# A change to a kernel

A Trainium2 kernel in Tile. Each change is traced through the code before it is run; then its result is given, and at the end why.

## The inputs

From the reference program:

~~~python
D_MODEL = 1024
BATCH = 1
SEQ = 512
DEPTH = 1
DEC_BATCH = 1
DEC_SEQ = 64
PAST_LEN = 256
CHUNK = 64
ML_HEADS = 4
ML_DHEAD = D_MODEL // ML_HEADS
ML_WIDTH = ML_HEADS * ML_DHEAD
CONV_W = 4
ATT_HEADS = 16
ATT_DHEAD = D_MODEL // ATT_HEADS
ATT_WIDTH = ATT_HEADS * ATT_DHEAD
BAND_CHUNKS = 8
MAX_REL = 128
D_FF = ((8 * D_MODEL) // 3 + 127) // 128 * 128
ALPHA = (2.0 * DEPTH) ** 0.25
BETA = (8.0 * DEPTH) ** -0.25
LN_EPS = 1e-5
NEG_INF = -1e30
SEG_SIZES = (ML_WIDTH,) * 4 + (ML_HEADS,) * 2 + (ATT_WIDTH,) * 3 + (D_MODEL,) * 2
SPLIT_IDX = [int(s) for s in np.cumsum(SEG_SIZES)[:-1]]
IN_WIDTH = int(sum(SEG_SIZES))
kernel_name = 'hybrid_streaming_mlstm_bandattn_step'
~~~

The reference program's inputs, by name, type and shape:

~~~text
x_prompt: float32 [1, 512, 1024]
x_sample: float32 [1, 64, 1024]
state_ml_conv: float32 [1, 1, 3, 2048]
state_ml_C: float32 [1, 1, 4, 256, 256]
state_ml_n: float32 [1, 1, 4, 256]
state_ml_m: float32 [1, 1, 4]
cache_att_k: float32 [1, 1, 256, 16, 64]
cache_att_v: float32 [1, 1, 256, 16, 64]
w_in: float32 [1, 1024, 9224]
b_ml_i: float32 [1, 4]
b_ml_f: float32 [1, 4]
ml_conv_w: float32 [1, 4, 2048]
ml_conv_b: float32 [1, 2048]
ml_norm_g: float32 [1, 1024]
att_rel_bias: float32 [1, 16, 257]
w_ml_proj: float32 [1, 1024, 1024]
w_att_proj: float32 [1, 1024, 1024]
w_out: float32 [1, 1024, 1024]
ffn1_w_gu: float32 [1, 1024, 5632]
ffn1_w_down: float32 [1, 2816, 1024]
ffn2_w_gu: float32 [1, 1024, 5632]
ffn2_w_down: float32 [1, 2816, 1024]
ln1_g: float32 [1, 1024]
ln1_b: float32 [1, 1024]
ln2_g: float32 [1, 1024]
ln2_b: float32 [1, 1024]
ln3_g: float32 [1, 1024]
ln3_b: float32 [1, 1024]
~~~

## The kernel

This version passes the check below. Parts that the changes do not touch are left out, as marked.

~~~python
import heapq
from collections import deque
from contextlib import ExitStack, nullcontext
import concourse.bass as bass
import concourse.tile as tile
from concourse import mybir
from concourse.masks import make_identity
from concourse._compat import with_exitstack
F32 = mybir.dt.float32
F32R = mybir.dt.float32r
I32 = mybir.dt.int32
AF = mybir.ActivationFunctionType
ALU = mybir.AluOpType
PSUM = bass.MemoryType.PSUM
P = 128
NP_ = 512
NS = 64
T = NP_ + NS
D = 1024
KT = D // P
FF = 2816
FT = FF // P
# ... lines 23 to 26 left out
ALPHA = 2.0 ** 0.25
EPS = 1e-5
# ... lines 29 to 35 left out
class Order:
# ... lines 37 to 46 left out
    def pop(self):
        t, _, fn = heapq.heappop(self.heap)
        self.now = max(self.now, t)
        fn()
    def tick(self):
        while self.heap and self.heap[0][0] <= self.now and self.ready <= self.now:
            t = self.now
            self.pop()
# ... lines 55 to 60 left out
    def force(self, cond):
        while not cond():
            if self.heap:
                self.pop()
            elif next(self.bg[0][1], self) is self:
                self.bg.popleft()
    def drain(self):
        while self.heap:
            self.pop()
@with_exitstack
def tile_layer(ctx: ExitStack, tc: tile.TileContext, ins, outs):
    nc = tc.nc
    PE, ACT, DVE, POOL, SP = nc.tensor, nc.scalar, nc.vector, nc.gpsimd, nc.sync
# ... lines 74 to 78 left out
    wpool = ctx.enter_context(tc.tile_pool(name="wpool", bufs=2))
    slots = ctx.enter_context(tc.tile_pool(name="slots", bufs=24))
# ... lines 81 to 90 left out
    def nm(s):
        uid[0] += 1
        return f"{s}_{uid[0]}"
    def slot(dt, pool=None, tag="s", **kw):
        return (pool or slots).tile([P, T], dt, tag=tag, name=nm(tag), **kw)
# ... lines 96 to 112 left out
    def transpose(out, in_, idn):
        PE.transpose(out, in_, idn)
        od.now += 110
    def act(out, in_, func=AF.Copy, **kw):
        return ACT.activation(out, in_, func, **kw)
    def tt(out, a, b, op, eng=None):
        return (eng or DVE).tensor_tensor(out, a, b, op=op)
    def stt(out, a, s, b, op0, op1):
        return DVE.scalar_tensor_tensor(out=out, in0=a, scalar=s, in1=b, op0=op0, op1=op1)
    def ts(out, a, s1, s2, op0, op1=None, eng=None):
        kw = {} if op1 is None else {"op1": op1}
        return (eng or DVE).tensor_scalar(out=out, in0=a, scalar1=s1, scalar2=s2, op0=op0, **kw)
    def pround(out, in_):
        return ts(out, in_, 1.0, 0.0, ALU.mult, ALU.add, eng=POOL)
    def blank(out, like, behind=None):
        with tc.issue_after(behind.ins) if behind is not None else nullcontext():
            ts(out, like, 0.0, 0.0, ALU.mult, ALU.add, eng=POOL)
    NWB = 4
    HOT = 300
    WARM = 8
    LAST = {1: 5, 2: 5}
# ... lines 134 to 140 stand in the diff
        | {("ap", j) for j in range(KT)} | {("gu2", 1, 1)}
    FILL = ((), (), (), (60, 61, 62))
    EARLY = [("gu2", 0, 0), ("gu2", 0, 1), ("gu2", 1, 0)]
    EARLY1 = []
    GR = 2150
    L_MEAN, L_STATS, L_SUMS, L_SPREAD = 300, 1440, 1300, 2300
    L_JOINT = 3200
    plan = []
    wst = {"dma": 0, "conv": 0, "taken": 0, "used": 0, "stop": 0}
    raws, parts = {}, {}
    k0a, added = [], {}
    class Stays:
        def __init__(self, tiles):
            self.tiles = tiles
        def __getitem__(self, key):
            a = key[1].start
            return self.tiles[a // 512][:, a % 512:a % 512 + P]
    class Pieces(Stays):
        def __getitem__(self, key):
            a, b = key[1].start, key[1].stop
            return self.tiles[a // 512][:, a % 512:a % 512 + b - a]
    def stay(c, raw):
        n = plan[c][1].shape[1]
        pieces = []
        for a in range(0, n, 512):
            m = min(512, n - a)
            hi, lo = stay_room.pop(0)()
            act(hi[:, :m], raw[:, a:a + m])
            tt(lo[:, :m], raw[:, a:a + m], f(hi[:, :m]), ALU.subtract)
            pieces.append((hi, lo))
        parts[c] = kept[plan[c][0]] = tuple(Stays(t) for t in zip(*pieces))
    stay_room = []
    def add_lo(lo, hi, src):
        act(lo, f(hi), scale=-1.0)
        return POOL.dma_start(lo, src, accum_op=ALU.add)
    def early(pool, key, group):
        c = [k for k, _ in plan].index(key)
        raw = wpool.tile([P, 1024], F32, tag="wr", name=nm("wr"), bufs=2)
        SP.dma_start(raw, plan[c][1])
        hi, lo = parts[c] = tuple(pool.tile([P, 1024], F32R, tag=t, name=nm(t), bufs=len(group)) for t in ("eh", "el"))
        act(hi, raw)
        add_lo(lo, hi, plan[c][1])
    ds = {}
    def split_ds(c):
        name, j, what = plan[c][0]
        hi = wpool.tile([P, 1024], F32R, tag="wh", name=nm("wh"), bufs=NWB)
        lo = wpool.tile([P, 1024], F32R, tag="wl", name=nm("wl"), bufs=NWB)
        if c in raws:
            ds["a" if what == "a" else "u"] = raws.pop(c)
        r1, r2 = ds.get("a"), ds.get("u")
        def put(a, t, behind=None):
            n = t.shape[1]
            ds["hi"] = act(hi[:, a:a + n], t)
# ... lines 194 to 200 stand in the diff
                q = ds["q"] = [room() for _ in range(2)]
                ds["r"] = [room() for _ in range(2)] if j else [q[1]] * 2
                for i in range(2):
                    tt(q[i], (r1[:, 512:], r2[:, :512])[i], r2[:, 512:], ALU.add)
                for i in range(2):
                    put(512 * i, q[i])
            elif what == "t":
                q = ds.pop("q")[1]
                for i, r in enumerate(ds.pop("r")):
                    tt(r, q, r1[:, 512 * (1 - i):512 * (2 - i)], ALU.add)
                    q = r
                    put(512 * i, r)
                del ds["a"]
            else:
                put(0, ds.pop("u")[:, :512])
        elif what == "t":
            q = ds["q"] = ds["room"]()
            tt(q, r2[:, :512], r2[:, 512:], ALU.add)
            tt(r2[:, 512:], r1[:, 512:], r2[:, 512:], ALU.add)
            for i in range(2):
                r = r1[:, 512 * (1 - i):512 * (2 - i)]
                tt(r, q, r, ALU.add)
                q = r
                put(512 * i, r)
            ds["t", j] = ds["hi"]
        elif what == "u":
            put(0, r2[:, 512:])
# ... lines 228 to 234 stand in the diff
    def pump(limit=2):
        while True:
            c = wst["conv"]
            if wst["dma"] < len(plan) and plan[wst["dma"]][0] in EARLY + EARLY1:
                wst["dma"] += 1
                continue
            if c < len(plan) and plan[c][0] in EARLY + EARLY1:
                if c not in parts:
                    return
                wst["conv"] += 1
                continue
            if wst["dma"] < min(len(plan), c + 2):
                i = wst["dma"]
                if plan[i][0][0][:2] == "ds" and plan[i][0][2] in ("tb" if plan[i][0][0] == "dsap" else "ub"):
# ... lines 249 to 256 stand in the diff
                    raws[i] = wpool.tile([P, 1024], F32, tag="wr", name=nm("wr"), bufs=2)
                    wst["load"] = SP.dma_start(raws[i][:, :src.shape[1]], src)
                wst["dma"] += 1
                continue
            if c < wst["stop"] and plan[c][0][0][:2] == "ds" and plan[c][0][2] == "b" and plan[c][0][0] != "dsap" and not ds.get("go"):
                return
            if c < wst["stop"] and plan[c][0][0][:2] == "ds" and c < wst["taken"] + 4 and wst["used"] < NWB:
                split_ds(c)
                wst["used"] += 1
                wst["conv"] += 1
                continue
            if c < wst["stop"] and plan[c][0][0][:2] != "ds" and c < wst["taken"] + limit and wst["used"] < NWB:
                raw = raws.pop(c)
                n = plan[c][1].shape[1]
                if plan[c][0] in STAY:
                    stay(c, raw)
                    wst["conv"] += 1
                    continue
                hi = wpool.tile([P, 1024], F32R, tag="wh", name=nm("wh"), bufs=NWB)
                if plan[c][0] == "if":
                    r3 = raw[:, :n].rearrange("p (k c) -> p k c", c=64)
                    h3 = hi.rearrange("p (k c) -> p k c", c=P)
                    act(h3[:, :, 0:64], r3)
                    tt(h3[:, :, 64:128], r3, f(h3[:, :, 0:64]), ALU.subtract)
                    parts[c] = (hi, None)
                else:
                    lo = wpool.tile([P, 1024], F32R, tag="wl", name=nm("wl"), bufs=NWB)
                    step = n if plan[c][0] not in PIECES else 512
                    for a in range(0, n, step):
                        step = min(step, n - a)
                        front = k0a[0] if plan[c][0] == ("in", 42) else wst["sq"] if plan[c][0] == ("in", 48) else None
                        with tc.issue_after(front.ins) if front is not None else nullcontext():
                            act(hi[:, a:a + step], raw[:, a:a + step])
                        if plan[c][0] in ADDED:
                            added[plan[c][0]] = add_lo(lo[:, :n], hi[:, :n], plan[c][1])
                            continue
                        before = wst.pop("behind", None)
                        with tc.issue_after(before.ins) if before is not None else nullcontext():
                            wst["lo"] = tt(lo[:, a:a + step], raw[:, a:a + step], f(hi[:, a:a + step]), ALU.subtract)
                    parts[c] = (hi, lo)
                wst["used"] += 1
                wst["conv"] += 1
                continue
            return
    def take(key):
        c = wst["taken"]
        assert plan[c][0] == key, (plan[c][0], key)
        wst["taken"] += 1
        if wst["conv"] <= c:
# ... lines 306 to 309 left out
    def done(c):
        del parts[c]
        wst["used"] -= plan[c][0] not in EARLY + EARLY1 and plan[c][0] not in STAY
# ... lines 313 to 327 left out
    def gemm(tiles, xs, cbs, passes=NORMAL, tags=None):
        ids = {}
        pss = {}
        last = {}
        for p, (tl, _) in enumerate(passes):
            for t in tl:
                last[t] = p
        for p, (tl, hl) in enumerate(passes):
            nch = len(tiles[tl[0]])
            for c in range(nch):
# ... lines 338 to 359 left out
                for t in tl:
                    if last[t] == p and not isinstance(ids[t, c], tuple):
# ... lines 362 to 365 left out
    def joined(keys, xs, cbs):
        pss = {(t, hf): bank("mm" if t == 0 else "aux")[:, :HALVES[hf][1]] for t in range(2) for hf in range(2)}
        last = len(DC) - 1
        for c, ts_ in [(c, (0, 1)) for c in range(last)] + [(last, (0,)), (last, (1,))]:
            ids = {t: take(keys[t][c]) for t in ts_}
            k0, nk = DC[c]
            for i in range(nk):
                ww = slice(i * P, (i + 1) * P)
                st, sp = k0 + i == 0, c == last and i == nk - 1
# ... lines 375 to 377 left out
                        xh, xl = xs.get(k0 + i, hf)
                        mm(pss[t, hf], wh[:, ww], hs(xh, hf), st, False)
                        mm(pss[t, hf], wh[:, ww], hs(xl, hf), False, False)
                        mm(pss[t, hf], wl[:, ww], hs(xh, hf), False, sp)
                        od.tick()
            for t in ts_:
                done(ids[t])
                if c == last:
                    for hf in range(2):
                        cbs[t](hf, pss[t, hf])
    def one(key):
        return [[(key, (0, KT))]]
    w_in = ins["w_in"]
    DC = ((0, 8), (8, 8), (16, 6))
    DS = (2, 4, 6)
    DL = 6
    CF = {5: (2,), 6: (0, 2), 7: (0, 2)}
    stops = []
    def plan_ffn(n):
        for j in range(CL[n]):
            for e in range(2):
# ... lines 399 to 405 stand in the diff
        for j, c, *again in order:
            if str(c)[0] in "atub":
                g = 1 - len(c) // 2
                k = f"ds{n}" if g else f"dsf{n}"
                plan.append(((k, j, c[0]), ins[f"w_dn{n}"][j + (c[0] == "t")][:, g * KT * P:(g + 1) * KT * P] if c[0] in "at" else None))
                continue
            k0, nk = DC[c]
            plan.append(((f"dn{n}", j, c, *again), ins[f"w_dn{n}"][j][:, k0 * P:(k0 + nk) * P]))
        stops.append(len(plan))
    def plan_in(cols_):
        for c in cols_:
            plan.append((("in", c), w_in[c]))
    plan_ffn(1)
    plan_in((48, 40, 32))
    plan.append(("if", ins["w_if"]))
    plan_in((59,))
    stops.append(len(plan))
    for j in range(1, KT):
        plan_in((*((49,) if j == 1 else ()), 40 + j, 32 + j))
    plan_in((*range(64, 70), 58))
    for j in range(0, KT, 2):
        a, b = ins["w_ap"][j], ins["w_ap"][j + 1]
        plan += [(("dsap", j, x), w) for x, w in (("a", a), ("u", b), ("b", b[:, :512]), ("t", None))]
# ... lines 429 to 431 left out
    plan += [(("mp", j), ins["w_mp"][j]) for j in range(KT)]
    plan += [(("o", j), ins["w_o"][j]) for j in range(KT)]
    plan_ffn(2)
    stops.append(len(plan))
    wst["stop"] = stops[0]
    X = Act([(slot(F32R), slot(F32R)) for _ in range(KT)])
# ... lines 438 to 440 left out
    xr = [slot(F32) for _ in range(KT)]
    for c in range(3):
        parts[c] = tuple(wpool.tile([P, 1024], F32R, tag=t, name=nm(t), bufs=NWB) for t in ("wh", "wl"))
    wst["dma"] = wst["conv"] = wst["used"] = 3
# ... lines 445 to 448 left out
    for k0 in range(0, KT, 2):
# ... lines 450 to 455 left out
        SP.dma_start(w0[:, 1, ww], ins["w_gu1"][FT, :, ww])
# ... lines 457 to 463 left out
    POOL.memset(one_, 1.0)
# ... lines 465 to 468 left out
    POOL.memset(mhalf, -0.5)
    ones_d = const.tile([P, P], F32, name="ones_d")
    POOL.memset(ones_d, 1.0 / D)
    onec = const.tile([P, 1], F32, name="onec")
    POOL.memset(onec, 1.0 / D)
# ... lines 474 to 476 left out
    for _ in range(WARM):
        PE.matmul(idle[:, 0:P], one_, one_, start=True, stop=True)
    def split_x(hf, k):
        hi, lo = X.p[k]
        a = ACT.activation(hs(hi, hf), hs(xr[k], hf), AF.Copy)
        wst["behind"] = tt(hs(lo, hf), hs(xr[k], hf), hs(f(hi), hf), ALU.subtract)
        return a
    prev = None
    for k0 in range(0, KT, 2):
        ww = slice(k0 * P, (k0 + 2) * P)
        for c in (0, 1, 2):
            hi, lo = parts[c]
            with tc.issue_after(prev.ins) if prev is not None else nullcontext():
                prev = ACT.activation(hi[:, ww], w0[:, c, ww], AF.Copy)
            tt(lo[:, ww], w0[:, c, ww], f(hi)[:, ww], ALU.subtract)
            if c < 2:
                with tc.issue_after(prev.ins):
                    prev = split_x(0, k0 + c)
    for k in range(KT):
        split_x(1, k)
    with tc.issue_after(prev.ins):
        act(ones_r, one_, scale=1.0 / P)
    first.close()
    def rsqrt_cols(pool, v, n, tag):
        y = pool.tile([P, n], F32, tag=tag, name=nm(tag))
        return y, POOL.tensor_tensor(y, v, mhalf[:, :n], op=ALU.pow)
    class Norm:
        def __init__(self, xs, scale, eps, gi, final=None, keep=False, away=None):
# ... lines 505 to 507 left out
            lp = self.lp = self.stack.enter_context(tc.tile_pool(name=nm("ln"), bufs=1, reuse_waits="tile"))
# ... lines 509 to 536 left out
        def collect(self, j, hf, ps):
# ... lines 538 to 547 left out
            else:
# ... lines 549 to 554 left out
                if j < KT - 1 and (self.away is None or j + 1 not in DS):
# ... lines 556 to 561 left out
        def take(self, j, cc, ps, op, last=False):
            d = self.d[j][:, cc]
            self.taken = tt(d, d, ps, op)
            if last:
# ... lines 566 to 571 left out
        def shift(self, hf, dh):
# ... lines 573 to 584 left out
            if self.away is not None and hf == 1:
                for j in range(2, DL):
                    later(600 if j < 4 else 12000, lambda j=j: self.whole(j))
        def moments(self, j, hf, dh):
# ... lines 589 to 595 left out
            last = tt(s2, s2, sq, ALU.add)
            if j == KT - 1 and self.away is not None:
                wst["behind"] = last
# ... lines 599 to 605 left out
        def stats(self, hf):
# ... lines 607 to 611 left out
            with tc.high_priority(offset=HOT):
# ... lines 613 to 615 left out
                if not hf and self.gi != 1:
                    wst["sq"] = square
                    stops.pop(0)
                    wst["stop"] = stops[0]
# ... lines 620 to 642 left out
        def rows(self):
            self.gb = [slot(F32)[:, :512] for _ in range(4)]
            for i, t in enumerate(self.gb):
                with tc.issue_after(wst["load"].ins):
                    SP.dma_start(t, ins["ln3"][:, i * 512:(i + 1) * 512])
        def turned(self, hf, dh, sq):
# ... lines 649 to 662 left out
            with tc.high_priority(offset=HOT):
                m = self.lp.tile([P, 3], F32, tag="m2", name=nm("m"), bufs=2)
                act(m[:, :nb], st[:, 0:nb])
                rs, _ = self.rsqrt(hf, st)
            z = {}
            for q in range(2):
                for b in range(nb):
                    z[b, q] = slot(F32)[:, :512]
                    last = stt(z[b, q], pts[b, q], m[:, b:b + 1], self.gb[q], ALU.subtract, ALU.mult)
            with tc.issue_after(last.ins):
# ... lines 673 to 686 left out
        def apply(self, j, hf, rb):
# ... lines 688 to 695 left out
            if self.final is None:
# ... lines 697 to 699 left out
                if self.keep:
                    with tc.issue_after(self.rounded.ins) if self.rounded is not None else nullcontext():
# ... lines 702 to 720 left out
    class Combos:
# ... lines 722 to 724 left out
        def tile(self):
            self.n += 1
            return slot(F32R, self.pool, "tx", bufs=self.nx) if self.n <= self.nx else slot(F32R)
        @hot(70)
        def put(self, n, i, ka, kb, room, behind=None):
            t, hi, lo = self.sums[2 * i + n], room(), room()
            act(hi, t)
            if n and i < 3:
                add_lo(lo, hi, t)
            else:
                with tc.issue_after(behind.ins) if behind is not None else nullcontext():
                    self.lo = tt(lo, t, f(hi), ALU.subtract)
            a, b = slice(0, HT_), slice(HT_, T)
            d = self.b.setdefault(i, {})
            d[ka], d[kb] = (hi[:, a], lo[:, a]), (hi[:, b], lo[:, b])
        def add(self, i):
            r1, r2 = self.raw[4 + i], self.raw[i]
            a, b = slice(0, HT_), slice(HT_, T)
            u, v = self.sums[2 * i], self.sums[2 * i + 1]
            tt(u[:, a], r1[:, a], r1[:, b], ALU.subtract)
            stt(v[:, a], u[:, a], -1.0, r2[:, b], ALU.mult, ALU.subtract)
            tt(u[:, b], r2[:, b], r1[:, b], ALU.subtract)
            return stt(v[:, b], v[:, a], -1.0, r2[:, a], ALU.mult, ALU.subtract)
        @hot(80)
        def make(self, middle):
            a, b = slice(0, HT_), slice(HT_, T)
            after = None
            for n, (ka, kb) in ((1, ("t2", "t4")), (0, ("t1", "t3"))):
                for i in range(4):
                    t, hi, lo = self.sums[2 * i + n], self.tile(), self.tile()
                    with tc.issue_after(after.ins) if after is not None else nullcontext():
                        last = ACT.activation(hi, t, AF.Copy)
                        if n or i < 2:
                            add_lo(lo, hi, t)
# ... lines 759 to 762 left out
                if n:
                    with tc.issue_after(last.ins):
                        after = middle()
# ... lines 766 to 771 left out
    def seven(name, j, blocks, X, Y, Z, step, own=False):
        ids = {}
        def product(ps, what, half, xk, start, stop):
            for w in "aubt" if name == "dsap" else "atub":
# ... lines 776 to 785 left out
        own = own or name == "dsap"
        product(X, "a", 1, "b11", True, False)
        ds["x1"] = step(1)
        ds["go"] = True
# ... lines 790 to 805 left out
    class Inner(Combos):
        def __init__(self, xs, raw):
            super().__init__(xs, raw, {})
        def tile(self):
            return slot(F32R)
        def part(self, i):
# ... lines 812 to 815 left out
            for n, (ka, kb) in ((1, ("t2", "t4")), (0, ("t1", "t3"))):
                t, hi, lo = self.sums.pop(2 * i + n), self.tile(), self.tile()
                act(hi, t)
                add_lo(lo, hi, t)
# ... lines 820 to 825 left out
    class Units:
# ... lines 827 to 833 left out
        def load(self, j):
# ... lines 835 to 839 left out
        def parts(self, src, small=False):
# ... lines 841 to 844 left out
                hi, lo = (wpool.tile([P, 1024], F32R, tag=t, name=nm(t), bufs=NWB) for t in ("wh", "wl"))
            self.last = ACT.activation(hi, src, AF.Copy)
            self.lo = tt(lo, src, f(hi), ALU.subtract)
            return [(hi[:, a:a + 512], lo[:, a:a + 512]) for a in range(0, n, 512)]
        @hot(30)
        def lead(self, j, pool=None):
# ... lines 851 to 853 left out
            add_lo(lo, hi, self.srcs[j][0])
            self.p[j] = {k: (hi[:, a:a + 512], lo[:, a:a + 512]) for k, a in (("a12", 0), ("a11", 512))}
        @hot(30)
        def prep(self, j, what):
# ... lines 858 to 872 left out
            elif what == "u":
                p["s3"], p["s1"] = self.parts(self.ws.pop(j)[0].rearrange("p a c -> p (a c)"))
# ... lines 875 to 877 left out
            return getattr(self, "last", None)
        def product(self, ps, j, wk, xk, start, last):
            wh, wl = self.p[j].pop(wk)
            for i in range(4):
                ww = slice(i * P, (i + 1) * P)
                xh, xl = self.x.b[i][xk]
                for a, b, lst in ((wh, xh, False), (wh, xl, False), (wl, xh, i == 3)):
                    mm(ps, a[:, ww], b, start and i == 0 and a is wh and b is xh, lst and last,
# ... lines 886 to 902 left out
        def run(self, tail):
            cur = ahead = None
            for j in self.js + [None]:
# ... lines 906 to 918 left out
                if j == self.js[0]:
                    with tc.issue_after((self.first or self.lo).ins):
                        after = self.prep(j, "u")
                    with tc.issue_after((self.last_sum or after).ins):
                        self.prep(j, "b")
                    ahead = self.begin(j + 1, "aux")
                with tc.issue_after(self.lo.ins):
# ... lines 926 to 945 left out
        def finish(self, u):
# ... lines 947 to 952 left out
            self.load(j + 3)
# ... lines 954 to 957 left out
    class GateUp(Units):
        def __init__(self, n, j0, hr, pool, wp, combos):
            w = ins[f"w_gu{n}"]
            super().__init__([(w[j], w[FT + j]) for j in range(FT)], j0, pool, wp, combos)
            self.hr = hr
        def outputs(self, u):
            h = u["h"] = self.hr.tile([P, T], F32, tag="h", name=nm("h"), bufs=FT + 1)
# ... lines 965 to 974 left out
    class Columns(Units):
# ... lines 976 to 978 left out
        def outputs(self, u):
            u["o"] = [slot(F32, self.out, "st", bufs=8) for _ in range(2)]
# ... lines 981 to 990 left out
    class Hidden(Act):
        def __init__(self, raw, pools):
            super().__init__()
            self.raw, self.pools, self.prev = raw, pools, (None, None)
        def upto(self, k):
            while len(self.p) <= min(k, FT - 1):
                j = len(self.p)
                pool, tag, n = self.pools[(j >= NH0) + (j >= NH1) + (j >= FT // 2)]
                hi, lo = (pool.tile([P, T], F32R, tag=tag, name=nm(tag), bufs=n) for _ in range(2))
                a, b = self.prev
                with tc.issue_after(a.ins) if j else nullcontext():
                    a = ACT.activation(hi, self.raw[j], AF.Copy)
                with tc.issue_after(b.ins) if j else nullcontext():
                    b = tt(lo, self.raw[j], f(hi), ALU.subtract)
                self.prev = a, b
                self.p.append((hi, lo))
        def get(self, k, hf):
            self.upto(k + 4)
            return self.p[k]
    def down_plain(n, t, hp, tile_banks, cs=(2,)):
        for c in cs:
            id_ = take((f"dn{n}", t, c))
# ... lines 1013 to 1023 left out
    def down_unit(name, n, j, blocks, ln, hp, before=False, after=(), last=(False, False), more=None):
        A, B = slice(0, HT_), slice(HT_, T)
        if before:
            V, W = bank()[:, :HT_], bank()[:, :HT_]
            down_plain(n, j + 1, hp, ((V, A, True), (W, B, True)))
        X, Y, Z = bank("mm")[:, :HT_], bank("aux")[:, :HT_], bank("mm")[:, :HT_]
        def step(n_):
            r = None
            if n_ in (1, 3):
                cc = (A, B)[n_ // 2]
                ln.take(j, cc, X, ALU.add)
                if before:
                    with tc.issue_after(ln.taken.ins):
                        ln.take(j + 1, cc, (V, W)[n_ // 2], ALU.add)
                r = ln.taken
            elif n_ in (2, 6) and not after:
                ln.take(j, (A, B)[n_ // 4], Y if n_ == 2 else Z, ALU.add, last[0])
            elif n_ in (4, 5, 7):
                ln.take(j + 1, A if n_ == 7 else B, Z if n_ == 4 else X, ALU.subtract, last[1] and n_ != 4)
            if more is not None:
                more(n_)
            return r
        seven(name, j, blocks, X, Y, Z, step, not after)
        if after:
            down_plain(n, j, hp, ((Y, A, False), (Z, B, False)), after)
            for ps, cc in ((Y, A), (Z, B)):
                ln.take(j, cc, ps, ALU.add)
    def down_tile(n, j, hp, ln, last):
        cs = (slice(0, HT_), slice(HT_, T))
        ps = [bank()[:, :HT_] for _ in cs]
        down_plain(n, j, hp, [(p, cc, True) for p, cc in zip(ps, cs)])
        for p, cc in zip(ps, cs):
            ln.take(j, cc, p, ALU.add, last)
    XD = [away("xd") for _ in range(KT)]
    def ffn(xs, n, gi, raw, final=None, prev=None):
        hh = {}
        with tc.tile_pool(name=nm("hr"), bufs=FT, side="right", reuse_waits="tile") as hr, \
                tc.tile_pool(name=nm("h0"), bufs=2 * NH0, side="right", reuse_waits="tile") as h0, ExitStack() as wstack:
            lastact = []
            SD = [[away(s) for s in ("sh", "sl")] for _ in range(8)]
            def gate_cb(j):
                def cb(hf, ps):
                    if j not in hh:
                        hh[j] = hr.tile([P, T], F32, tag="h", name=nm("h"), bufs=FT + 1)
                    lastact[:] = [ACT.activation(hs(hh[j], hf), ps, AF.Silu)]
                return cb
            def up_cb(j):
                def cb(hf, ps):
                    with tc.issue_after(wst["lo"].ins) if prev is None and j == 0 else nullcontext():
# ... lines 1073 to 1076 left out
            combos = Combos(xs, raw, [hr.tile([P, T], F32, tag="h", name=nm("h"), bufs=FT + 1) for _ in range(8)])
            j0 = CL[n]
            un = GateUp(n, j0, hr, None, None, combos)
            def weights():
                un.wp = wstack.enter_context(tc.tile_pool(name=nm("sw"), bufs=1, side="right", reuse_waits="tile"))
                un.load(j0)
                un.load(j0 + 1)
            if prev is None:
                for i in range(4):
                    with tc.issue_after(wst["behind"].ins):
                        combos.last = wst["behind"] = combos.add(i)
# ... lines 1088 to 1090 left out
            else:
# ... lines 1092 to 1095 left out
                for i in range(4):
                    combos.last = combos.add(i)
                for i in range(4):
                    combos.put(1, i, "t2", "t4", lambda: slot(F32R))
                estack.close()
                prev.close()
            with wstack, tc.tile_pool(name=nm("st"), bufs=1, side="right", reuse_waits="tile") as un.tp, \
                    tc.tile_pool(name=nm("sx"), bufs=1, side="right", reuse_waits="tile") as sx:
                combos.pool = un.pool = sx
                hp_ = Hidden(hh, [(h0, "h0", 2 * NH0), None, None, (hr, "h", FT + 1)])
                def fore():
                    a_, b_ = slice(0, HT_), slice(HT_, T)
                    def part(k, t, hi):
                        act(hi, f(t))
                        SP.dma_start(SD[k][0], f(hi))
                        last = tt(t, f(t), f(hi), ALU.subtract)
                        SP.dma_start(SD[k][1], f(t))
                        return last
                    for i in range(4):
                        r1, r2 = hh[4 + i], hh[i]
                        u, hu, v, hv = (hr.tile([P, T], F32R, tag="h", name=nm("su"), bufs=FT + 1) for _ in range(4))
                        yield tt(f(u[:, a_]), r1[:, a_], r1[:, b_], ALU.subtract)
                        yield stt(f(v[:, a_]), f(u[:, a_]), -1.0, r2[:, b_], ALU.mult, ALU.subtract)
                        yield tt(f(u[:, b_]), r2[:, b_], r1[:, b_], ALU.subtract)
                        yield stt(f(v[:, b_]), f(v[:, a_]), -1.0, r2[:, a_], ALU.mult, ALU.subtract)
# ... lines 1121 to 1123 left out
                def aside():
                    if len(hh) > 8:
                        with tc.issue_after(un.lo.ins):
                            next(forth, None)
                un.aside = aside
                def hr_done(j, h, last):
                    hh[j] = h
                    if j == 8:
                        with tc.issue_after(last.ins):
                            hp_.upto(NH0 - 1)
                un.hr_done = hr_done
                def middle():
                    with tc.issue_after(lastact[0].ins):
                        return un.prep(j0, "a")
                if prev is None:
                    combos.make(middle)
                    gemm([key(1, 1)], xs, [up_cb(1)])
                    with tc.issue_after(combos.last.ins):
                        un.prep(j0, "s")
                    un.prep(j0, "t")
                else:
                    with tc.issue_after(combos.last.ins):
                        un.prep(j0, "s")
                    un.prep(j0, "t")
                    for i in range(4):
                        combos.put(0, i, "t1", "t3", combos.tile, un.lo)
                    combos.rest()
                un.load(j0 + 2)
                def tail():
                    stops.pop(0)
                    wst["stop"] = stops[0]
                    pump(2)
                un.run(tail)
            if final is not None:
                HALVES[:], BLOCKS[:] = HALVES_[1], BLOCKS_[1]
            n1, n2 = 2 * (NH1 - NH0), FT - 2 * NH1
            with tc.tile_pool(name=nm("h1"), bufs=n1, side="right", reuse_waits="tile") as h1, \
                    tc.tile_pool(name=nm("hc"), bufs=n2, side="right", reuse_waits="tile") as hc:
                hp_.pools[1:3] = (h1, "hb", n1), (hc, "hc", n2)
                hp_.upto(7)
                ln = Norm(xs, 2.0 * ALPHA, 4.0 * EPS, gi, final, keep=final is None,
                          away=[ins["xT"][:, k] for k in range(KT)] if prev is None else XD)
                with tc.issue_after(wst["load"].ins):
                    for j in range(DL):
                        ln.fetch(j, SP)
                inner = Inner(hp_, [hh[k] for k in range(8, 16)])
                for i in range(4):
                    later(9000 + 2200 * i, lambda i=i: inner.part(i))
                ds["room"] = lambda: hr.tile([P, T], F32, tag="h", name=nm("q"), bufs=FT + 1)[:, :512]
                joined([[(f"dn{n}", j, c) for c in range(3)] for j in range(2)], hp_, [ln.cb(j) for j in range(2)])
                od.force(lambda: len(inner.b) == 4)
                inner.rest()
                def stay_tiles(pool, tag, k):
# ... lines 1177 to 1184 stand in the diff
                with tc.issue_after(ln.taken.ins):
                    for j in (DL, DL + 1):
                        ln.whole(j)
                down_unit(f"ds{n}", n, 4, inner.b, ln, hp_)
# ... lines 1189 to 1199 stand in the diff
                            fb[i][ka], fb[i][kb] = (hi[:, a], lo[:, a]), (hi[:, b], lo[:, b])
                for i in range(4):
                    (h1, l1), (h2, l2) = hp_.p[4 + i], hp_.p[i]
# ... lines 1203 to 1209 stand in the diff
                    gemm([[((f"dn{n}", j, c) + (1,) * hl[0], DC[c]) for c in CF[j]]], hp_, [ln.cb(j)], (((0,), hl),))
        return ln
    ln1 = ffn(X, 1, 0, xr)
    H = ln1.out
    gstack = ExitStack()
    gp = gstack.enter_context(tc.tile_pool(name="gate", bufs=1, side="right", reuse_waits="tile"))
    mr = gp.tile([P, T + 66], F32R, name="mr")
    sel = gp.tile([P, 4], F32R, name="sel")
    scol = gp.tile([4, 8], F32, name="scol")
    tcol = gp.tile([P, 5, 16], F32, name="tcol")
    tstack = ExitStack()
    tp = tstack.enter_context(tc.tile_pool(name="gtmp", bufs=1, side="right", reuse_waits="tile"))
    rows = tp.tile([P, T], F32, name="rows")
    mw = tp.tile([64, T + 66], F32, name="mw")
    mrow, wd = mw[0:4, 0:T], mw[0:4, T:]
    li, fx, t2, t3 = (tp.tile([4, T], F32, name=s) for s in ("li", "fx", "t2", "t3"))
    t1 = rows[0:4, :]
    z4 = gp.tile([4, 1], F32, name="z4")
    SP.dma_start(scol[:, 0:4], ins["gcol"])
    POOL.memset(z4, 0.0)
    POOL.memset(rows, 0.0)
    POOL.memset(mw, 0.0)
# ... lines 1232 to 1235 left out
    POOL.memset(tcol[:, 4, :], 1.0)
    scales = tp.tile([P, 4, 4], F32, name="scales")
    POOL.memset(scales, 1.0)
    POOL.memset(scales[:, 1, :], 1.0 / 16)
# ... lines 1240 to 1252 left out
    def gate_rows():
        with tc.issue_after(un.last_sum.ins):
# ... lines 1255 to 1302 left out
    OT = []
    apool = [None]
    NK = T + NPAST
    def out_cb(t, key, j):
        def cb(hf, ps):
            with tc.issue_after(k0a[0].ins) if j == 1 and key == "v" else nullcontext():
# ... lines 1309 to 1312 left out
    def att_qkv(j):
        ap_ = apool[0]
        st = {}
        def bias():
# ... lines 1317 to 1320 left out
            def mask():
                for e in range(2):
                    POOL.memset(G[0:64, e, 448:512], NEG)
            later(4000, mask)
        vc = vcs[j % 2]
        if j == 0:
            st["G"], vp, kp = G0, vp0, kp0
            with tc.issue_after(combos.last.ins):
                for e in range(2):
                    POOL.memset(G0[e][0:64, 448:512], NEG)
# ... lines 1331 to 1336 left out
        def v_past():
            for b in range(2):
                with tc.issue_after(added["in", 42].ins) if j < 2 else nullcontext():
                    pround(vc[:, 5 + b, :, 0:64], vp4[:, b])
                tt(vc[:, 5 + b, :, 64:128], vp4[:, b], f(vc[:, 5 + b, :, 0:64]), ALU.subtract, POOL)
# ... lines 1342 to 1371 left out
        def dup(src, c0, n, e):
# ... lines 1373 to 1376 left out
            if n == T:
                new[e] = pround(h_[r, cc], src[r])
                if j == 0:
                    k0a[:] = [act(h_[o, cc], src[r])]
                else:
                    POOL.dma_start(h_[o, cc], h_[r, cc])
                tt(l_[r, cc], src[r], f(h_[r, cc]), ALU.subtract)
                if j == 0:
                    DVE.tensor_copy(l_[o, cc], f(l_[r, cc]))
                else:
                    POOL.dma_start(l_[o, cc], l_[r, cc])
            else:
                with tc.issue_after(new[1].ins):
                    pround(h_[r, cc], src[r])
                    if j:
                        POOL.dma_start(h_[o, cc], h_[r, cc])
                    else:
                        pround(h_[o, cc], src[r])
                    tt(l_[r, cc], src[r], f(h_[r, cc]), ALU.subtract, POOL)
                    if j:
                        POOL.dma_start(l_[o, cc], l_[r, cc])
# ... lines 1398 to 1423 left out
    def att_core(j, st):
# ... lines 1425 to 1477 left out
        def score_s():
# ... lines 1479 to 1487 left out
            POOL.memset(sc[:, 320:384], 0.0)
# ... lines 1489 to 1524 left out
    combos = Combos(H, ln1.d, [slot(F32, stp, "st", bufs=8) for _ in range(8)], NX_IN)
    GD = {c: away("gd") for c in (0, 1, 2, 3, 6, 7)}
    VD, OD = [away("vd") for _ in range(KT)], [away("od") for _ in range(KT)]
# ... lines 1528 to 1530 left out
    def keep_o(c, tiles):
        for e in range(2):
            last = act(tiles[e], tiles[e], AF.Sigmoid)
            SP.dma_start(OD[c + e], tiles[e])
        if c == 0:
            with tc.issue_after(last.ins):
# ... lines 1537 to 1552 left out
    un.load(0)
    un.load(1)
# ... lines 1555 to 1561 left out
    for i in range(4):
        combos.last = combos.add(i)
# ... lines 1564 to 1566 left out
    G0 = [slot(F32)[:, 0:512] for _ in range(2)]
# ... lines 1568 to 1571 left out
    with tc.tile_pool(name="cx", bufs=1, side="right", reuse_waits="tile") as cx:
# ... lines 1573 to 1575 left out
        def room():
            free[0] -= 1
            return slot(F32R) if free[0] >= 0 else combos.tile()
        for i in range(4):
            combos.put(1, i, "t2", "t4", room)
        with tc.issue_after(combos.last.ins):
            un.prep(0, "s")
        un.prep(0, "t")
        for i in range(4):
            combos.put(0, i, "t1", "t3", room, un.lo)
# ... lines 1586 to 1588 left out
        un.load(2)
        def tail():
            stops.pop(0)
            wst["stop"] = stops[0]
# ... lines 1593 to 1605 left out
    vcs = [apool[0].tile([P, 7, 2, P], F32R, name=nm("vc")) for _ in range(2)]
# ... lines 1607 to 1618 left out
    DK = [dram.tile([P, DW], F32, name=nm("dk")) for _ in range(4)]
    dkstack, sgd = ExitStack(), []
    def decay_rows(h):
# ... lines 1622 to 1630 left out
        def factors(b):
# ... lines 1632 to 1634 left out
            with tc.issue_after(sgd[-1].ins):
                act(d, Mb[:w, s0:s0 + n], AF.Exp, scale=-1.0, bias=tcol[:w, b, h:h + 1])
            POOL.affine_select(out=d[:, 0:w], in_=d[:, 0:w], pattern=[[1, w]], compare_op=ALU.is_ge, fill=0.0,
                               base=0, channel_multiplier=-1)
            if b == 4:
                with tc.issue_after(sgd[-1].ins):
# ... lines 1641 to 1645 left out
    for j in range(KT):
# ... lines 1647 to 1652 left out
        if j == 3:
# ... lines 1654 to 1663 left out
            def os_split():
# ... lines 1665 to 1674 left out
                for i in range(4):
                    r1, r2 = OT[4 + i], OT[i]
# ... lines 1677 to 1679 left out
                    tt(r1[:, a], r1[:, a], r1[:, b], ALU.subtract)
                    tt(r1[:, b], r2[:, b], r1[:, b], ALU.subtract)
                    stt(r2[:, b], r1[:, a], -1.0, r2[:, b], ALU.mult, ALU.subtract)
                    stt(r2[:, a], r2[:, b], -1.0, r2[:, a], ALU.mult, ALU.subtract)
# ... lines 1684 to 1697 left out
            OB = [{} for _ in range(4)]
# ... lines 1699 to 1706 left out
    MD = [away("md") for _ in range(KT)]
    def ap_pair(j):
# ... lines 1709 to 1729 left out
        seven("dsap", j, OB, X, Y, Z, step)
# ... lines 1731 to 1741 left out
    hp = hstack.enter_context(tc.tile_pool(name="hp", bufs=8, reuse_waits="tile"))
    HF = []
    mstack = ExitStack()
    mp = mstack.enter_context(tc.tile_pool(name="ml", bufs=1, reuse_waits="tile"))
# ... lines 1746 to 1748 left out
    W4 = [mp.tile([P, NS], F32R, name=nm("W4")) for _ in range(2)]
    hf_ = mp.tile([P, 5, 258], F32, name="hf")
    POOL.memset(hf_[NS:P, 4, :], 0.0)
# ... lines 1752 to 1754 left out
    POOL.memset(zero, 0.0)
# ... lines 1756 to 1761 left out
    POOL.memset(R[:, 0:3], 0.0)
    def conv_start(ct):
        def cb(hf, ps):
# ... lines 1765 to 1768 left out
            else:
# ... lines 1770 to 1772 left out
                POOL.tensor_copy(conv_st[:, ct, 0:3], R[:, 512:515])
                POOL.tensor_copy(conv_st[:, ct, 3:6], R[:, 579:582])
        return cb
    def conv_rest(ct, scale, room, tail=None):
# ... lines 1777 to 1781 left out
        hi, lo = room(), room()
# ... lines 1783 to 1785 left out
        def fin():
            rounded[0] = act(hi, q, scale=scale)
            later(1040, lambda: stt(lo, q, scale, f(hi), ALU.mult, ALU.subtract))
            if tail is not None:
                POOL.tensor_copy(tail, q[:, NP_:])
        later(2800, fin)
        return q, hi, lo
    def turn5(src, sink):
        for b0, nb in ((0, 4), (4, 1)):
            w = P if b0 < 4 else NS
            ps = bank()
            for b in range(nb):
                a = (b0 + b) * P
                transpose(ps[:w, b * P:(b + 1) * P], src[:, a:a + w], ident)
# ... lines 1800 to 1808 left out
    def ml_kq(h):
        st = {"k": [], "q": [], "og": [slot(F32, hp, "og") for _ in range(2)]}
# ... lines 1811 to 1851 left out
        for e in range(2):
# ... lines 1853 to 1855 left out
            _, hi, lo = conv_rest(ct, 1.0, lambda: slot(F32R, mp, "qk", bufs=4), qtail[:, e, :])
# ... lines 1857 to 1859 left out
    def ml_decay(h, st):
# ... lines 1861 to 1866 left out
        c0, c0v = st.pop("c0", None) or load_c0(h)
# ... lines 1868 to 1874 left out
        def carry_parts():
            with tc.issue_after(rounded[0].ins) if h == 0 else nullcontext():
# ... lines 1877 to 1911 left out
    def ml_late(h, st):
        W, (c0, ch, cl), wdb, qs_ = st["W"], st["C"], st["wdb"], st["qs"]
        mv = mp.tile([P, 5, 2], F32, tag="mv", name=nm("mv"))
        dn = mp.tile([P, 5, 2], F32, tag="dn", name=nm("dn"))
        cf = mp.tile([P, 2, 258], F32, tag="cf", name=nm("cf"))
        cfh, cfl = (mp.tile([P, 2, 258], F32R, tag=t, name=nm(t)) for t in ("cfh", "cfl"))
        hc_ = mp.tile([P, 2, 258], F32, tag="hc", name=nm("hc"))
# ... lines 1919 to 1975 left out
        def norm():
            den, emt = hf_[:, :, 256], tcol[:, :, 8 + h]
            r, v = dn[:, :, 0], dn[:, :, 1]
# ... lines 1979 to 1985 left out
            rs, _ = rsqrt_cols(mp, var, 5, "mrs")
            tt(rs, rs, r, ALU.mult)
            stt(v, mv[:, :, 0], -1.0, rs, ALU.mult, ALU.mult)
            for b in range(5):
                w = P if b < 4 else NS
                if b % 2:
                    act(hf_[:w, b, 0:256], hf_[:w, b, 0:256], AF.Identity, bias=dn[:w, b, 1:2], scale=rs[:w, b:b + 1])
# ... lines 1993 to 2007 left out
        def start():
            POOL.memset(mv, 0.0)
# ... lines 2010 to 2064 left out
    def mp_cb(j):
        def cb(hf, ps):
# ... lines 2067 to 2069 left out
            tt(m, m, s, ALU.add, POOL)
# ... lines 2071 to 2095 left out
def kernel(**inputs):
# ... lines 2097 to 2111 left out
    for i in range(3):
        cols[:, C_LN + 16 * i:C_LN + 16 * i + 8] = colvec(a[f"ln{i + 1}_g"][0])
        cols[:, C_LN + 16 * i + 8:C_LN + 16 * i + 16] = colvec(a[f"ln{i + 1}_b"][0])
# ... lines 2115 to 2148 left out
    feed, ins = {}, {}
    for k, v in arrays.items():
        feed[f"in_{k}"] = v
        ins[k] = nc.dram_tensor(f"in_{k}", v.shape, mybir.dt.from_np(v.dtype), kind="ExternalInput").ap()
# ... lines 2153 to 2156 left out
    o = {k: np.asarray(r[f"out_{k}"]) for k, _ in _OUTS}
# ... lines 2158 to 2172 left out
~~~

## The check

Each version is built for the chip and then run in the instruction-level simulator with its race detector on. The run must end, and the outputs must be finite and agree with the reference within bounds. A version can fail by a data race, a semaphore race, a deadlock, NaN or inf, wrong values, a read of memory that it has not written, or a refusal by the build. The simulator fills memory that was never written with NaN and refuses most reads of bytes that still belong to an earlier tile. Tile gives a tile its slot at its first write; tiles of one tag take their slots in the order in which the code first writes them, while other ready work may be reordered; a deadlock over slots is found when the kernel is built.

## Change 1, to the kernel above

~~~diff
--- before.py
+++ after.py
@@ -134,7 +134,7 @@
     CL = {1: 2, 2: 2}
     NX, NX_IN = 10, 11
     NH0, NH1 = 1, 6
-    PIECES = {("in", 48), ("in", 40), ("in", 32), ("dn1", 3, 2), ("dn2", 3, 2)}
+    PIECES = {("in", 48), ("in", 40), ("in", 32), *((f"dn{n}", j, 2) for n in (1, 2) for j in (2, 3, 4))}
     STAY = {(f"dn{n}", j, c) for n in (1, 2) for j in (6, 7) for c in (0, 2)}
     kept = {}
     ADDED = {("in", c + j) for c in (32, 40) for j in range(2, KT)} | {("in", c) for c in (*range(8), *range(10, 16), *range(56, 59), *range(60, 72))} \
@@ -194,7 +194,11 @@
             with tc.issue_after(behind.ins) if behind is not None else nullcontext():
                 tt(lo[:, a:a + n], t, f(hi[:, a:a + n]), ALU.subtract)
         if what == "a":
-            put(0, r1)
+            if name == "dsap":
+                put(0, r1)
+            else:
+                act(hi, r1)
+                add_lo(lo, hi, plan[c][1])
         elif name == "dsap":
             if what == "u":
                 room = lambda: (slot(F32, opool[0], "o") if j else slot(F32))[:, :512]
@@ -228,7 +232,8 @@
             put(512, ds.pop("q"))
             del ds["a"]
         else:
-            put(0, ds.pop("u")[:, :512], ds.pop("x1", None))
+            act(hi[:, :512], ds.pop("u")[:, :512])
+            add_lo(lo[:, :512], hi[:, :512], plan[c - 2][1][:, :512])
             ds["go"] = False
         parts[c] = (hi, lo)
     @hot(30)
@@ -249,8 +254,8 @@
                     wst["dma"] += 1
                     continue
                 src = plan[i][1]
-                if plan[i][0][0][:2] == "dn" and plan[i][0][1:] == (3, 2):
-                    raws[i] = Pieces([slot(F32)[:, :512], slot(F32)[:, :512]])
+                if plan[i][0] in PIECES and plan[i][0][0] != "in":
+                    raws[i] = Pieces([ds["pieces"](), ds["pieces"]()])
                     for a in (0, 512):
                         wst["load"] = SP.dma_start(raws[i][:, a:min(a + 512, 768)], src[:, a:min(a + 512, 768)])
                 else:
@@ -399,7 +404,7 @@
                 plan.append(((f"gu{n}", j, e), ins[f"w_gu{n}"][e * FT + j]))
         stops.append(len(plan))
         order = [(j, c) for c in range(3) for j in range(2)]
-        order += [(3, 2)] + [(2, x) for x in "atub"] + [(2, 2)] + [(4, x) for x in "atub"] + [(6, x) for x in "atub"] + [(4, 2)]
+        order += [(j, x) for j in DS for x in "atub"] + [(j, 2) for j in (2, 3, 4)]
         order += [(j, x + "0") for j in (2, 4) for x in "atub"]
         order += [(j, c) for j in range(LAST[n], KT) for c in CF[j]]
         order += [(LAST[n], c, 1) for c in CF[LAST[n]]]
@@ -1177,8 +1182,9 @@
                     return lambda: tuple(slot(F32R) if k is None else pool.tile([P, T], F32R, tag=tag, name=nm(tag), bufs=k)
                                          for _ in range(2))
                 kept.clear()
-                stay_room[:] = [stay_tiles(hc, "hc", n2)] * 3 + [stay_tiles(slots, "s", None)] * 4 + [stay_tiles(hr, "h", FT + 1)]
-                down_unit(f"ds{n}", n, 2, inner.b, ln, hp_, before=True, after=(2,))
+                stay_room[:] = [stay_tiles(slots, "s", None)] * 4 + [stay_tiles(hr, "h", FT + 1)] * 4
+                ds["pieces"] = lambda: hr.tile([P, T], F32, tag="h", name=nm("wc"), bufs=FT + 1)[:, :512]
+                down_unit(f"ds{n}", n, 2, inner.b, ln, hp_)
                 with tc.issue_after(ds["t", 2].ins):
                     for j in (DL, DL + 1):
                         ln.fetch(j, ACT)
@@ -1189,11 +1195,11 @@
                 fb = [{} for _ in range(4)]
                 def more(m):
                     a, b = slice(0, HT_), slice(HT_, T)
-                    if m in (1, 5):
-                        e = int(m == 1)
+                    if m in (5, 6):
+                        e = int(m == 5)
                         for i in range(4):
-                            hi, lo = (hr.tile([P, T], F32R, tag="h", name=nm("fr"), bufs=FT + 1) if e else slot(F32R)
-                                      for _ in range(2))
+                            hi, lo = (slot(F32R) if e else hc.tile([P, T], F32R, tag="hc", name=nm("fr"), bufs=n2) if i < 3
+                                      else hr.tile([P, T], F32R, tag="h", name=nm("fr"), bufs=FT + 1) for _ in range(2))
                             POOL.dma_start(hi, SD[2 * i + e][0])
                             POOL.dma_start(lo, SD[2 * i + e][1])
                             ka, kb = ("t2", "t4") if e else ("t1", "t3")
@@ -1203,7 +1209,8 @@
                     a, b = slice(0, HT_), slice(HT_, T)
                     fb[i].update(b11=(h1[:, a], l1[:, a]), b21=(h2[:, a], l2[:, a]), b22=(h2[:, b], l2[:, b]))
                 down_unit(f"ds{n}", n, DL, inner.b, ln, hp_, more=more)
-                down_tile(n, 4, hp_, ln, False)
+                for j in (2, 3, 4):
+                    down_tile(n, j, hp_, ln, False)
                 down_unit(f"dsf{n}", n, 2, fb, ln, hp_, last=(True, True))
                 down_unit(f"dsf{n}", n, 4, fb, ln, hp_, last=(True, False))
                 for j, hl in [(j, (hf,)) for hf in (0, 1) for j in range(LAST[n], KT)]:
~~~

### Trace

1. The diff in order.
   - `PIECES` gains `(2,2)` and `(4,2)` for both n.
   - `split_ds` "a" for non-dsap becomes `act(hi, r1)` plus `add_lo`, which touches tags wh and wl and the POOL queue.
   - "b" gets the same treatment on 512 columns, with `plan[c - 2]` as source, and no longer pops `x1`.
   - The raw load of pieces takes tiles from `ds["pieces"]` (pool hr, tag "h") instead of tag "s".
   - `order` becomes ds2, ds4, ds6, then (2,2), (3,2), (4,2).
   - `stay_room` drops hc and takes 4 pairs from slots and 4 from hr.
   - ds2 loses `before` and `after`.
   - `more` moves from m 1/5 to m 5/6; its tiles move to slots (e=1), hc (i<3) and hr (i=3).
   - Three `down_tile` calls replace one.

2. Does the take order match the plan? After `joined` (six keys) the plan holds a,t,u,b for j=2, 4, 6, then (2,2), (3,2), (4,2), then dsf2 and dsf4. The calls are `down_unit` 2, 4, DL=6, then `for j in (2, 3, 4): down_tile`, then dsf2, dsf4. `seven` goes through `"atub"` for these names. The assert in `take` holds at each printed point.

3. Is every contribution still added once? For ds2, `before` gave tile 3 its chunk 2 and `after=(2,)` gave tile 2 its chunk 2 inside Y and Z. With `after=()`, steps 2 and 6 run `ln.take(j, ..., Y if n_ == 2 else Z, ALU.add, last[0])`, and `own` becomes `not after`, True. That is the form the passing ds4 call already has. Chunk 2 of tiles 2 and 3 now comes from `down_tile`, as for 4. Tile 5 still takes chunk 2 through `CF[5]`. The `last` flags sit on dsf2 (True, True) and dsf4 (True, False), both after the new calls. The sums are complete.

4. Is `plan[c - 2][1]` the right source for "b"? In order a,t,u,b, c-2 is "t", whose weight is `w_dn[j+1]` with the same column group g, because `c[0] == "t"` selects j+1. `raws` of "t" becomes `ds["u"]`, r2. The "t" branch overwrites only `r2[:, 512:]`; `r2[:, :512]` keeps the loaded values until "b". So hi is a rounding of exactly the DRAM columns that the accumulate adds to -hi. For "a", `plan[c][1]` is `w_dn[j]` with 1024 columns and r1 is unmodified when "a" converts. dsap has its own "b" line and is excluded from the new "a", so its order a,u,b,t does not meet c-2.

5. Are the new operands legal? `add_lo` writes lo on ACT and issues an accumulating DMA from POOL; the Trainium skill on DMA ties accumulate and cast to GpSimd, and that is the issuer here. That page also warns about another access to the same bytes in between: the ACT write, the DMA and the matmul reads all name the tile lo, so Tile orders them. The DRAM source is an input nobody writes. `ds["hi"]` is no longer set by "a", but `ds["t", j] = ds["hi"]` follows two `put` calls in "t". A leftover `ds["x1"]` is only overwritten.

6. Is `ds["pieces"]` defined before its first call? The DMA pointer stays below `c + 2`. (2,2) is 12 places after the last joined key, so conv must stand at ds6 "b". A ds conversion needs `c < taken + 4`, and ds2 "b" needs `go`, set inside `seven`. The lambda is set before `down_unit(ds, 2)`. For n=2 it is set again, with the new hr.

7. Conversion reads `raw[:, 0:512]` and `raw[:, 512:768]`; `Pieces` maps the second to tile 1, columns 0:256. No unwritten byte is read. The other keys in `PIECES` start with "in" and go to the normal load.

8. Slots of tag "h" (23). Hidden j=11..21 gives 22 tiles. k 16..21 (12 tiles) lives to the end; k 11..15 (10 tiles) is last read by ds6. Before that one slot is free, and "q" of each t uses it in turn. The pieces of (2,2) may be written in code order while ds6 is in progress, so they can wait for ds6's matmuls. Does ds6 need anything behind that wait? Its a and t loads precede on SP, its q precedes in tag order, u and b convert before (2,2), and the fetches of DL and DL+1 go on ACT. The waiting conversion feeds only `down_tile(2)`. After ds6, 11 slots are open: 6 pieces + 2 fr + 1 q = 9.

9. Later "h" use: stay takes 8 tiles for (7,0) and (7,2), when pieces are consumed. 12 + 8 + 2 fr + 1 q = 23, which just fits even if fr and q were still alive. Eight pieces of STAY match eight `stay_room` entries: 2 each for (6,0), (6,2), (7,0), (7,2).

10. hc (n2 = 10): j=6..10. k 8..10 are 6 tiles freed after ds6; k 6, 7 stay for dsf and for chunk 0 of 6 and 7. fr takes 3 × 2 = 6. Exact, and the old stay tiles no longer compete.

11. POOL order: fr loads at m=6 wait for ds6's last reads of k 8..10, while ds6's "b" now also needs a POOL DMA. Could that DMA stand behind the fr loads? "b" converts once `ds["go"]` is set after step 1, `c < taken + 4` holds as soon as "a" is taken, and used is then at most 3 by a, t, u. The pump is entered again for later takes, before steps 5 and 6 unless those lines differ (776 to 785 and 790 to 805 are left out). The move of `more` from m=1 to m=5 keeps "b" ahead of fr. No printed line puts it behind.

12. Slots "s" (24): inner.b holds 16 until ds6. fr e=1 takes 8 at m=5, where fr e=0 took 8 before, and stay takes 8 in both versions. The two slots once held by the pieces of (3,2) are no longer asked for, so demand does not grow.

13. PSUM: `down_tile` takes two banks from `bank()`, each evacuated by `ln.take`; V and W of ds2 are gone. Tile orders each tile's reads before its bank's reuse.

14. Weighing. No printed line yields wrong data: sources, shapes and sums close. The remaining risk is a slot or queue cycle: hc and "h" fit exactly, and the lines of `seven` that would settle "b" against fr are left out. The riskiest new access is the accumulate into lo of "b" from `plan[c - 2][1][:, :512]`, closed by `"t"` writing only `r2[:, 512:]`. The forecast is a pass, with deadlock as the next likeliest.

Verdict before the run: it passes the check (chance of passing: 75 in 100).

### Result

The version deadlocked.

~~~text
DeadlockException: Deadlock detected!
Tile fr_602_3973 (needed by I-3975, InstDMACopy from kernel.py::1203) is waiting for a slot of tag 'hc' of pool 'hc_445' (bufs=10); all of that tag's slots are held by hc_456_3103, hc_457_3104, hc_458_3107, hc_459_3108, hc_480_3193, hc_481_3194, hc_482_3209, hc_483_3210, hc_484_3225, hc_485_3226.
Tile h_542_3488 (needed by I-3490, InstTensorTensor from kernel.py::119) is waiting for a slot of tag 'h' of pool 'hr_40' (bufs=23); all of that tag's slots are held by h_432_2932, h_492_3257, h_493_3258, h_500_3289, h_501_3290, h_508_3317, h_509_3318, h_516_3349, h_517_3350, h_524_3381, h_525_3382, h_526_3397, h_527_3398, h_528_3413, h_529_3414, h_530_3429, h_531_3430, h_532_3445, h_533_3446, h_534_3461, h_535_3462, h_541_3487, q_540_3475.
Tile wh_543_3526 (needed by I-3528, InstActivation from kernel.py::117) is waiting for a slot of tag 'wh' of pool 'wpool' (bufs=4); all of that tag's slots are held by wh_502_3296, wh_505_3302, wh_536_3468, wh_538_3473.
Tile s_594_3944 (needed by I-3946, InstDMACopy from kernel.py::1203) is waiting for a slot of tag 's' of pool 'slots' (bufs=24); all of that tag's slots are held by s_464_3117, s_465_3119, s_466_3121, s_467_3123, s_468_3125, s_469_3127, s_488_3238, s_489_3239, s_490_3243, s_491_3244, s_496_3276, s_497_3277, s_498_3281, s_499_3282, s_512_3330, s_513_3331, s_514_3335, s_515_3336, s_520_3368, s_521_3369, s_522_3373, s_523_3374, s_566_3722, s_567_3724.
Tile wr_557_3634 (needed by I-3635, InstDMACopy from kernel.py::263) is waiting for a slot of tag 'wr' of pool 'wpool' (bufs=2); all of that tag's slots are held by wr_507_3306, wr_545_3532.
If the tiles on a line above must be live at the same time, raise bufs= for their tag or give some of them another tag.
  line 2161, in kernel: with tile.TileContext(nc) as tc:
~~~

## Trying a fix

Tag "h" holds 20 tiles of Hidden j=11..20, likely the raw `h_432_2932` of j=21, `h_541_3487` (its hi) and `q_540_3475`: 23. `h_542_3488`, the lo of j=21, waits. `q_540` lives until ds2 "u" converts; that needs `wh_543_3526`, whose four slots hold ds2 "a" and "t" (`wh_536`, `wh_538`) and the last two joined chunks (`wh_502`, `wh_505`). Those chunks wait for the missing lo. The `order` line set this off: (3, 2) no longer stands before "a", so after `take` of (0, 2) two joined chunks plus "a" and "t" make `NWB` = 4; before, (3, 2) filled the fourth place. A repair can write Hidden 21 before the first q. `ds["room"]` fits: each q passes there and the new order stays.

~~~diff
--- before.py
+++ after.py
@@ -1175,5 +1175,8 @@
                 for i in range(4):
                     later(9000 + 2200 * i, lambda i=i: inner.part(i))
-                ds["room"] = lambda: hr.tile([P, T], F32, tag="h", name=nm("q"), bufs=FT + 1)[:, :512]
+                def q_room():
+                    hp_.upto(FT - 1)
+                    return hr.tile([P, T], F32, tag="h", name=nm("q"), bufs=FT + 1)[:, :512]
+                ds["room"] = q_room
                 joined([[(f"dn{n}", j, c) for c in range(3)] for j in range(2)], hp_, [ln.cb(j) for j in range(2)])
                 od.force(lambda: len(inner.b) == 4)
~~~

The pair of j=21 now takes slots 22 and 23 beside its raw tile, whose release leaves one slot for q. The last joined matmuls can then end and free wh for "u". Later calls of `upto` add nothing. The risk is a second cycle behind the first: fr loads standing before the accumulate of ds6 "b" on POOL, or the pieces, or the stay tiles, whose count fits exactly. A pass is somewhat likelier than not. Chance of passing: 66 in 100.

The patched version passed the check.

The run confirms that writing the last hidden pair before q removes the deadlock; the patched version was not run on a chip. The patch cures the fault for the check and keeps the new `order`. It gives up only the later making of pair 21. Forcing the pair in `joined` before the take of (0, 2) may be another place; that was not run. Before the take of (1, 2) would be too late, since q is first written while the group of (0, 2) runs.

Two wordings need correction. Before the change (3, 2) was third and "a" filled the fourth place. "Each q passes there" leaves out dsap, whose q comes from its own `room = lambda:`. The raw tile's identity was, as its "likely" says, inferred.

## Why change 1 failed

The rule comes from the stated check: a tile gets its slot at its first write, and tiles of one tag are first written in code order. Where the tag has no slots for both, a lazily made pair therefore has to be written before any temporary of its tag whose release depends on that pair.

Before the change, (3, 2) stood ahead of ds2 in `order`. Two joined chunks, (3, 2) and "a" reached the limit in `wst["used"] < NWB`. So "t", and with it `q`, came only after a joined chunk was done, which was after all hidden pairs.

On a chip. The build stops while the instructions are being ordered, so no program exists and nothing reaches a chip.

The trace in hindsight. Step 8 went wrong: "Before that one slot is free, and "q" of each t uses it in turn." It assumed that all 22 hidden tiles exist, and every raw tile is gone, when q is first written. While j=21 is converted, its raw tile and its pair stand beside the 20 finished tiles, so no slot is left for q.

The order was printed: `self.upto(k + 4)`, chunk `(16, 6)` in `DC`, and the ds rule `c < wst["taken"] + 4 and wst["used"] < NWB`.

Step 2 checked the new `order` only against the take assert, never against conversion time. Step 6 cites the ds rule only to date `ds["pieces"]`, not the first q, and places (2,2) twelve places after the last joined key; it is thirteen. Step 14 ranked deadlock next and named the exact fit of "h", but it took that fit from step 9's later moment and otherwise pointed at "b" against fr; neither is this cycle. The patched version passed with that order of "b" and fr untouched.

To carry over. When a plan reorder lets a look-ahead converter reach an item earlier, recount its temporaries' tag at that earlier moment, with lazily made tiles and their unread sources included, and follow what must run before the temporary is freed.
